# Splitting the batch loads between the SP and GpSimd queues, with full-width loads for the first six batches

A Trainium2 kernel in Tile, reviewed for correctness before it was run.

## The reference

~~~python
import numpy as np
def setup_inputs():
    batch, heads, seq_q, seq_k = 16, 8, 256, 256
    return {
        "x": np.random.randn(batch, heads, seq_q, seq_k).astype(np.float32),
        "lengths": np.random.randint(seq_k // 2, seq_k, size=batch).astype(np.int32),
    }
def reference(x: np.ndarray, lengths: np.ndarray) -> np.ndarray:
    batch, heads, seq_q, seq_k = x.shape
    result = np.zeros_like(x)
    for b in range(batch):
        length = lengths[b]
        masked = x[b, :, :, :length].copy()
        masked = masked - np.max(masked, axis=-1, keepdims=True)
        exp_masked = np.exp(masked)
        result[b, :, :, :length] = exp_masked / np.sum(exp_masked, axis=-1, keepdims=True)
    return result.astype(np.float32)
import numpy as _np_drawn
_drawn = setup_inputs
def setup_inputs():
    _np_drawn.random.seed(256373062)
    return _drawn()
~~~

## The kernel before

This version passed the check below.

~~~python
from contextlib import ExitStack
import concourse.bass as bass
import concourse.tile as tile
from concourse import bass_utils, mybir
from concourse._compat import with_exitstack
F32 = mybir.dt.float32
BF16 = mybir.dt.bfloat16
I32 = mybir.dt.int32
ALU = mybir.AluOpType
EXP = mybir.ActivationFunctionType.Exp
SP = mybir.EngineType.SP
DVE = mybir.EngineType.DVE
ACT = mybir.EngineType.Activation
@with_exitstack
def kernel_body(
    ctx: ExitStack,
    tc: tile.TileContext,
    x: bass.AP,
    lengths: bass.AP,
    out: bass.AP,
):
    nc = tc.nc
    P = nc.NUM_PARTITIONS
    batch, heads, seq_q, seq_k = x.shape
    rows = heads * seq_q
    assert rows % P == 0
    nt = rows // P
    half = nt // 2
    x_f = x.rearrange("b h q k -> b (h q) k").rearrange("b (p t) k -> b p t k", p=P)
    out_f = out.rearrange("b h q k -> b (h q) k").rearrange("b (p t) k -> b p t k", p=P)
    slots = min(12, batch)
    ahead = min(6, batch)
    widths = [160, 168, 176, 184, 192, 200, 208]
    low = widths[0]
    mid = seq_k // 2
    pool = ctx.enter_context(tc.tile_pool(name="all", bufs=1))
    psum = ctx.enter_context(tc.tile_pool(name="psum", bufs=1, space=bass.MemoryType.PSUM))
    xt = pool.tile([P, slots, nt, seq_k], F32, name="xt")
    word64 = pool.tile([1, batch], mybir.dt.int64, name="word64")
    word = word64.bitcast(I32)
    len_b = pool.tile([1, batch], BF16, name="len_b")
    ones = pool.tile([1, P], BF16, name="ones")
    len_f = psum.tile([P, batch], F32, name="len_f")
    len_s = pool.tile([P, batch], F32, name="len_s")
    iota_i = pool.tile([P, seq_k], I32, name="iota_i")
    iota_h = pool.tile([P, seq_k], F32, name="iota_h")
    cap = pool.tile([P, 4, seq_k], F32, name="cap")
    row_sum = pool.tile([P, batch, nt], F32, name="row_sum")
    inv_sum = pool.tile([P, batch, nt], F32, name="inv_sum")
    warm = pool.tile([P, 1], F32, name="warm")
    with tc.tile_critical(no_gpsimd_drain=True):
        sem = lambda n: ctx.enter_context(nc.semaphore(n))
        s_word = sem("s_word")
        s_ones = sem("s_ones")
        s_lenb = sem("s_lenb")
        s_lenf = sem("s_lenf")
        s_ld = [sem(f"s_ld{b}") for b in range(batch)]
        early = batch - slots
        s_st = [sem(f"s_st{b}") for b in range(early)] + [sem("s_st")] * slots
        s_iota = sem("s_iota")
        s_fill = sem("s_fill")
        s_v = sem("s_v")
        s_min = sem("s_min")
        s_exp = sem("s_exp")
        s_out = sem("s_out")
        def length(engine, b):
            return nc.values_load(
                word[0:1, 2 * b : 2 * b + 1],
                engines=[engine],
                skip_runtime_bounds_check_because="compared with constants, never an address",
            )
        def narrow(b, w):
            nc.sync.dma_start(
                out=xt[:, b % slots, :, :w], in_=x_f[b, :, :, :w]
            ).then_inc(s_ld[b], 16)
        def pick(v, b, ws):
            if len(ws) == 1:
                narrow(b, ws[0])
                return
            m = (len(ws) - 1) // 2
            with nc.sync.If(v <= ws[m]):
                pick(v, b, ws[: m + 1])
            with nc.sync.Else():
                pick(v, b, ws[m + 1 :])
        narrow(0, seq_k)
        nc.scalar.dma_start(out=word64, in_=lengths[None, :]).then_inc(s_word, 16)
        nc.sync.wait_ge(s_word, 16)
        for b in range(1, ahead):
            nc.sync.wait_ge(s_fill, b)
            pick(length(SP, b), b, [low, seq_k])
        for b in range(batch):
            nc.sync.wait_ge(s_out, b + 1)
            nc.sync.dma_start(out=out_f[b], in_=xt[:, b % slots]).then_inc(s_st[b], 16)
            n = b + ahead
            if n < batch:
                if n < slots:
                    nc.sync.wait_ge(s_fill, n)
                else:
                    nc.sync.wait_ge(s_st[n - slots], 16)
                pick(length(SP, n), n, widths + [seq_k])
        nc.sync.wait_ge(s_st[-1], 16 * slots)
        nc.gpsimd.memset(ones, 1.0).then_inc(s_ones, 1)
        nc.gpsimd.iota(
            iota_i, pattern=[[1, seq_k]], base=0, channel_multiplier=0
        ).then_inc(s_iota, 1)
        for b in range(1, slots):
            nc.gpsimd.memset(xt[:, b, :, low:], 0.0).then_inc(s_fill, 1)
        nc.tensor.wait_ge(s_ones, 1)
        nc.tensor.wait_ge(s_lenb, 1)
        nc.tensor.matmul(len_f, lhsT=ones, rhs=len_b, start=True, stop=True).then_inc(s_lenf, 1)
        v = 0
        def step(ins):
            nonlocal v
            v += 1
            ins.then_inc(s_v, 1)
        nc.vector.wait_ge(s_iota, 1)
        step(nc.vector.tensor_scalar(out=iota_h, in0=iota_i, scalar1=0.5, scalar2=None, op0=ALU.add))
        nc.vector.wait_ge(s_word, 16)
        nc.vector.tensor_copy(out=len_b, in_=word[:, ::2]).then_inc(s_lenb, 1)
        nc.vector.wait_ge(s_lenf, 1)
        step(nc.vector.tensor_copy(out=len_s, in_=len_f))
        nc.vector.wait_ge(s_v, v)
        def make_cap(b):
            step(
                nc.vector.tensor_scalar(
                    out=cap[:, b % 4, :],
                    in0=iota_h,
                    scalar1=len_s[:, b : b + 1],
                    scalar2=-1.0e30,
                    op0=ALU.subtract,
                    op1=ALU.mult,
                )
            )
            return v
        cap_at = {b: make_cap(b) for b in range(2)}
        def clip(b, lo, hi):
            t = xt[:, b % slots]
            return nc.vector.tensor_tensor(
                out=t[:, :, lo:hi],
                in0=t[:, :, lo:hi],
                in1=cap[:, b % 4, None, lo:hi].to_broadcast([P, nt, hi - lo]),
                op=ALU.min,
            )
        def mask(b):
            if b + 1 < batch and b + 1 not in cap_at:
                cap_at[b + 1] = make_cap(b + 1)
            v_len = length(DVE, b)
            nc.vector.wait_ge(s_v, cap_at[b])
            nc.vector.wait_ge(s_ld[b], 16)
            with nc.vector.If(v_len < mid):
                clip(b, 0, mid)
            clip(b, mid, seq_k).then_inc(s_min, 1)
        mask(0)
        for b in range(batch):
            if b + 1 < batch:
                mask(b + 1)
            t = xt[:, b % slots]
            for h in range(2):
                s = slice(h * half, (h + 1) * half)
                nc.vector.wait_ge(s_exp, 2 * b + h + 1)
                step(nc.vector.reciprocal(out=inv_sum[:, b, s], in_=row_sum[:, b, s]))
                nc.vector.wait_ge(s_v, v)
                ins = nc.vector.tensor_tensor(
                    out=t[:, s, :],
                    in0=t[:, s, :],
                    in1=inv_sum[:, b, s, None].to_broadcast([P, half, seq_k]),
                    op=ALU.mult,
                )
            ins.then_inc(s_out, 1)
        nc.scalar.activation(out=warm, in_=nc.const_aps.tensor(0.0, (P, 1), F32), func=EXP)
        for first, last in ((0, slots), (slots, batch)):
            with nc.Fori(first, last, 1, engines=[ACT]) as i:
                nc.scalar.wait_ge(s_min, i + 1)
                slot = i - first
                for j in range(nt):
                    e = xt[:, bass.ds(slot, 1), j, :]
                    ins = nc.scalar.activation(
                        out=e,
                        in_=e,
                        func=EXP,
                        accum_out=row_sum[:, bass.ds(i, 1), j],
                    )
                    if (j + 1) % half == 0:
                        ins.then_inc(s_exp, 1)
_INS = ['x', 'lengths']
_OUTS = [((16, 8, 256, 256), 'float32')]
def kernel(**inputs):
    import numpy as _np
    import concourse.bacc as _bacc
    import concourse.tile as _tile
    from concourse import mybir as _mybir
    from concourse.bass_utils import run_bass_kernel_spmd as _run
    nc = _bacc.Bacc("TRN2", target_bir_lowering=False, num_devices=1)
    arrays, args = {}, []
    for name in _INS:
        a = _np.ascontiguousarray(inputs[name])
        if a.dtype.kind in "iu":
            a = a.astype(_np.int64)
        arrays[f"in_{name}_dram"] = a
        args.append(nc.dram_tensor(f"in_{name}_dram", a.shape, _mybir.dt.from_np(a.dtype), kind="ExternalInput").ap())
    for i, (shape, dtype) in enumerate(_OUTS):
        dt = _mybir.dt.from_np(_np.dtype(dtype))
        args.append(nc.dram_tensor(f"out_{i}_dram", shape, dt, kind="ExternalOutput").ap())
    with _tile.TileContext(nc) as tc:
        kernel_body(tc, *args)
    r = _run(nc, [arrays], core_ids=[0])
    got = tuple(r.results[0][f"out_{i}_dram"] for i in range(len(_OUTS)))
    return got[0]
~~~

## The change

The kernel computes a length-masked softmax for 16 batches through 12 SBUF slots. This version loads the first `ahead` batches at full width at once, without waiting for the lengths or for any fill. From batch 6 on, GpSimd reads each length and issues a narrow load when one of `widths` suffices, while SP issues the full-width load only for lengths above 208. GpSimd can therefore run ahead of SP's store loop, and the fills for slots 1 to 5 are no longer needed.

~~~diff
--- before.py
+++ after.py
@@ -10,8 +10,9 @@
 EXP = mybir.ActivationFunctionType.Exp
 SP = mybir.EngineType.SP
 DVE = mybir.EngineType.DVE
 ACT = mybir.EngineType.Activation
+POOL = mybir.EngineType.Pool
 @with_exitstack
 def kernel_body(
     ctx: ExitStack,
     tc: tile.TileContext,
@@ -68,44 +69,54 @@
                 word[0:1, 2 * b : 2 * b + 1],
                 engines=[engine],
                 skip_runtime_bounds_check_because="compared with constants, never an address",
             )
-        def narrow(b, w):
-            nc.sync.dma_start(
+        def narrow(engine, b, w):
+            engine.dma_start(
                 out=xt[:, b % slots, :, :w], in_=x_f[b, :, :, :w]
             ).then_inc(s_ld[b], 16)
         def pick(v, b, ws):
             if len(ws) == 1:
-                narrow(b, ws[0])
+                if ws[0] < seq_k:
+                    narrow(nc.gpsimd, b, ws[0])
                 return
             m = (len(ws) - 1) // 2
-            with nc.sync.If(v <= ws[m]):
+            with nc.gpsimd.If(v <= ws[m]):
                 pick(v, b, ws[: m + 1])
-            with nc.sync.Else():
+            with nc.gpsimd.Else():
                 pick(v, b, ws[m + 1 :])
-        narrow(0, seq_k)
+        narrow(nc.sync, 0, seq_k)
         nc.scalar.dma_start(out=word64, in_=lengths[None, :]).then_inc(s_word, 16)
+        for b in range(1, ahead):
+            narrow(nc.sync, b, seq_k)
         nc.sync.wait_ge(s_word, 16)
-        for b in range(1, ahead):
-            nc.sync.wait_ge(s_fill, b)
-            pick(length(SP, b), b, [low, seq_k])
         for b in range(batch):
             nc.sync.wait_ge(s_out, b + 1)
             nc.sync.dma_start(out=out_f[b], in_=xt[:, b % slots]).then_inc(s_st[b], 16)
             n = b + ahead
             if n < batch:
                 if n < slots:
-                    nc.sync.wait_ge(s_fill, n)
+                    nc.sync.wait_ge(s_fill, n - ahead + 1)
                 else:
                     nc.sync.wait_ge(s_st[n - slots], 16)
-                pick(length(SP, n), n, widths + [seq_k])
+                v = length(SP, n)
+                with nc.sync.If(v > widths[-1]):
+                    narrow(nc.sync, n, seq_k)
         nc.sync.wait_ge(s_st[-1], 16 * slots)
         nc.gpsimd.memset(ones, 1.0).then_inc(s_ones, 1)
         nc.gpsimd.iota(
             iota_i, pattern=[[1, seq_k]], base=0, channel_multiplier=0
         ).then_inc(s_iota, 1)
-        for b in range(1, slots):
+        for b in range(ahead, slots):
             nc.gpsimd.memset(xt[:, b, :, low:], 0.0).then_inc(s_fill, 1)
+        nc.gpsimd.wait_ge(s_word, 16)
+        for n in range(ahead, batch):
+            if n < slots:
+                nc.gpsimd.wait_ge(s_fill, n - ahead + 1)
+            else:
+                nc.gpsimd.wait_ge(s_st[n - slots], 16)
+            v = length(POOL, n)
+            pick(v, n, widths + [seq_k])
         nc.tensor.wait_ge(s_ones, 1)
         nc.tensor.wait_ge(s_lenb, 1)
         nc.tensor.matmul(len_f, lhsT=ones, rhs=len_b, start=True, stop=True).then_inc(s_lenf, 1)
         v = 0
~~~

## The check

The check is the build for the chip, then a run in the instruction-level simulator with its race detector on. The run must end, and the outputs must be finite and agree with the reference within bounds. The ways it can end:

A. it passes
B. a data race: two accesses to the same memory (SBUF, PSUM or DRAM) that nothing orders, a PSUM bank conflict among them
C. a semaphore race: a wait that different increments can meet, or an increment or clear that is not ordered with a wait and can change what the wait sees
D. deadlock or hang: instructions wait on each other for ever, whether the build finds the cycle, the simulator stops, or the run times out
E. NaN or inf turns up in an output or on the way
F. wrong values: finite, but they differ from the reference by more than the check allows
G. a read of memory that was never written or still holds another tile's data, or an access out of bounds
H. the build refuses the kernel: no space, an operand or instruction that the hardware rules do not allow, or a check of the builder such as low-precision accumulation
I. the chip stops the program with an error

## The review, before the run

**Exactly one load per batch.** This is the largest risk, since two engines now decide separately.
- SP loads batch n only under `nc.sync.If(v > widths[-1])`, that is v > 208.
- GpSimd walks [160, 168, 176, 184, 192, 200, 208, 256]. Its rightmost path tests `v <= 208`, and its last leaf emits nothing because of `if ws[0] < seq_k`.
- Length 208 goes to GpSimd and 209 to SP. The conditions are complementary, so `s_ld[n]` rises by 16 once and `nc.vector.wait_ge(s_ld[b], 16)` has one possible cause per run.
- Batches 0 to 5 are loaded by SP only, because both later loops start at `ahead`.

**`s_fill`.** `range(ahead, slots)` gives six memsets for slots 6 to 11. The waits `n - ahead + 1` run from 1 for n=6 to 6 for n=11. All increments come from GpSimd in order. Both possible issuers wait, so a load that overlaps columns 160 and up of its slot follows the memset on either path.

**Unwritten bytes.** Slots 0 to 5 first receive all 256 columns. Slots 6 to 11 have columns 160 to 255 zeroed and at least 0 to 159 loaded. No column is read before a write. Batches 12 to 15 reuse slots 0 to 3, where columns past w hold finite old results. The `ALU.min` with `cap` drives those to about -5e29 or lower, and Exp gives 0.

**Slot reuse.** Batches 12 to 15 wait on `s_st[n - slots]`, that is `s_st[0]` to `s_st[3]`. Each is a separate semaphore raised by one store. The store follows `s_out`, which follows the last multiply, so the DVE and ACT accesses to the slot are ordered too. GpSimd running ahead touches only fresh slots until n=12.

**Progress.** GpSimd needs `s_word`, its own fills and the first four stores, none of which depends on a later GpSimd load. A long batch n is issued by SP after `s_out` reaches n-5. DVE first needs it in `mask(n)` at trip n-1, by which time `s_out` can reach n-1. For n=12, SP at b=6 waits for store 0, issued long before. No cycle was found.

**Lengths.** `word` is written once by the ACT-queue DMA. SP and GpSimd each wait for `s_word` at 16 before `length`. DVE is unchanged.

**Python names.** `v` now briefly holds a register value, but `v = 0` precedes `step` and every DVE count. `pick` takes `v` as a parameter. Nothing leaks.

**GpSimd DMA limits.** There is no cast and no transpose. One load is 128 x 16 runs of 640 to 832 bytes, about 129 descriptors per engine. Six back to back are about 774. At 16 bytes each that is about 12 KiB, if each engine's ring has one partition's 16 KiB of scratch. The Trainium skill's DMA page ("DMA: Bandwidth & Descriptors") says a GpSimd DMA posts all 16 increments whatever its shape, so the 16-count wait holds for both issuers.

**Space.** `xt` takes 192 KiB per partition and the rest under 9 KiB, against about 208 KiB usable with the descriptor scratch reserved. Nothing was enlarged.

**End of the critical section.** `no_gpsimd_drain=True` now covers GpSimd DMAs. Each is waited for by DVE through `s_ld`, and the final stores by SP through `s_st[-1]`, so none is in flight at the end.

**Numerics.** The maths is unchanged: Exp without max subtraction on normal data, fp32 sums, and masked columns exactly zero.

**Least trusted place.** It is the pairing of `pick` on GpSimd with the SP `If`. One `s_ld[n]` is named by increments on a software queue and a hardware queue, and the last `nc.gpsimd.Else()` has an empty body. At run time only one increment fires and an empty branch is harmless, so only a static rule of the builder could object.

Chances: A 74, B 4, C 6, D 4, E 1, F 2, G 2, H 6, I 1.

Forecast: A.

## The result

The version passed the check. It also gave the right result on a Trainium2 chip.

## An earlier try

An earlier version of this change failed with a data race:

~~~text
RaceCondition: Single-core race (core 0)
WRITE(xt_61) without proper synchronization with prior op WRITE(xt_61) which is Pool instruction #9, but this WRITE is only synchronized with Pool instructions through #7. The current op is SDMA packets on HWDGE queue of SP (qSPDynamicHW) engines 0,1,2,3,4,5,6,7,8,9,10,11,12,13,14,15 (#8 on engine 0).
Prior Instruction I-203 :  PL Memset out=[dt.float32@xt_61_set+28832:[[49152, 128], [256, 16], [1, 96]]] mode=Const constant=0  update:S[s_fill]++1
Current Instruction I-100 :  SP DMACopy out=[dt.float32@xt_61_set+28672:[[49152, 128], [1, 4096]]] in=[dt.float32@in_x_dram_set+3670016:[[4096, 128], [1, 4096]]] queue=qSPDynamicHW mode=Copy oob_is_err=True cce_op=AluOpType.bypass single_packet=False ant_dge_precooked=True  update:S[s_ld7]+=16
~~~

From that version to this one:

~~~diff
--- before.py
+++ after.py
@@ -94,7 +94,9 @@
             nc.sync.dma_start(out=out_f[b], in_=xt[:, b % slots]).then_inc(s_st[b], 16)
             n = b + ahead
             if n < batch:
-                if n >= slots:
+                if n < slots:
+                    nc.sync.wait_ge(s_fill, n - ahead + 1)
+                else:
                     nc.sync.wait_ge(s_st[n - slots], 16)
                 v = length(SP, n)
                 with nc.sync.If(v > widths[-1]):
~~~

## Which parts matter

Each of these was run through the same check:

- the change without its part at lines 97 to 100 (from `nc.sync.wait_ge(s_fill, n)`) of the kernel before: was refused by the build ("AssertionError: Expecting 1 register for engine Pool, found [], valid engines are [SP] /   line 214, in kernel: kernel_body(tc, *args) /   line 101, in kernel_body: pick(length(SP, n), n, widths + [seq_k])")
- the change without its part at lines 106 to 108 (from `for b in range(1, slots):`) of the kernel before: failed with a data race ("RaceCondition: Single-core race (core 0) / WRITE(xt_61) without proper synchronization with prior op WRITE(xt_61) which is Pool instruction #8, but this WRITE is only synchronized with Pool instructions through #4. The current op is SDMA packets on HWDGE queue of SP (qSPDynamicHW) engines 0,1,2,3,4,5,6,7,8,9,10,11,12,13,14,15 (#1 on engine 0). / Prior Instruction I-208 :  PL Memset out=[dt.float32@xt_61_set+4256:[[49152, 128], [256, 16], [1, 96]]] mode=Const constant=0  update:S[s_fill]++1")

## Why

**Full-width SP loads against the fills.** Slots 6 to 11 have columns 160 to 255 zeroed by GpSimd, and SP may write all 256 columns of the same slot. The order comes from `nc.sync.wait_ge(s_fill, n - ahead + 1)`.

The fill loop is `range(ahead, slots)`, so slot 6 is the first increment and slot 11 the sixth. The waits run from 1 to 6 and name the right memset each time.

The earlier try decides this place. In it SP had a wait between the store and the load only when `n >= slots`, and the run failed with a data race. The memset offset 28832 is 7 x 4096 + 160, which is slot 7, column 160. The other write starts at 28672, which is slot 7, column 0, and updates `s_ld7`.

The report says SP was synchronised with Pool only through #7, while the memset is #9. The likely reading is that SP reached back to the iota through `s_out` and DVE's wait on `s_iota`, but to no fill. The added wait closes that gap.

**Early loads against the fills.** Batches 1 to 5 are now loaded by SP at full width with no wait. That is safe only because the fills start at `ahead` and leave slots 1 to 5 alone.

The run that kept the old `range(1, slots)` shows the slip. It raced on memset offset 4256, which is 4096 + 160, so slot 1. SP was then synchronised with Pool only through #4, while that memset is #8. That run also lacked the GpSimd load loop, but the race came first, so it shows nothing about the loop.

**The register and the branch on one engine.** `pick` now branches with `nc.gpsimd.If`, so the length must be loaded for Pool, as `v = length(POOL, n)` does. Keeping `pick(length(SP, n), n, widths + [seq_k])` was refused by the build: "Expecting 1 register for engine Pool, found [], valid engines are [SP]". Because it stopped there, the old wait `s_fill >= n` was never exercised. With only six increments it could not be met from n = 7 on (not run).

**One load per batch.** SP loads when `v > widths[-1]`, which is above 208. GpSimd's tree loads at 208 and below, and its 256 leaf emits nothing. The two conditions are complementary, so `s_ld[n]` gets 16 exactly once. An overlap would give two writers of one slot, and a gap would leave DVE waiting (neither was seen: the run without the GpSimd loop stopped at a race first).

**Narrow loads.** For batches 6 to 11, a load of 168 to 208 columns overlaps the memset of its slot. GpSimd waits on `s_fill` before issuing it, although the memset is its own. Dropping that wait was not run.

**Slot reuse.** Batches 12 to 15 wait on `s_st[0]` to `s_st[3]` at 16, on whichever engine issues. Each has a single store. That store follows `s_out`, which follows the last multiply. Columns past the load width keep finite softmax results, which `ALU.min` with `cap` drives to -5e29 or lower, and Exp makes them zero.

**Not settled.** The shown check uses one seeded set of lengths. Branches those lengths do not take rest on reading alone. Each race report names one conflict, so it does not show that there were no others.

## On a chip

The version also gave the right result on a Trainium2 chip, but whether that run used other lengths is not shown. The Trainium skill's "Debugging Trainium Hangs" says too many descriptors for the SBUF carveout on the Pool queue can hang. Nothing shown says whether the simulator models that, and the chip run speaks only for the loads it issued.

## The review in hindsight

The forecast was right. The step that the earlier try bears out was the `s_fill` count: six memsets for slots 6 to 11, waits of 1 to 6, and the remark that "both possible issuers wait". The earlier try failed exactly where the SP side lacked that wait.

The review also noted that batches 0 to 5 are loaded by SP only and that slots 0 to 5 first receive all 256 columns. It did not say that the early loads are safe from a race because the fills begin at `ahead`. It used the new range for counting and for unwritten bytes, while the run with the old range raced on slot 1.

It named the pairing of GpSimd's `pick` with the SP `If` on one `s_ld[n]` as the least trusted place. The check accepted that pairing, while the failures among the shown runs lay in the fills and in the register's engine. The descriptor estimate was hedged and no run above confirms the figure.

## What to carry to other kernels

When loads move to another engine or start earlier, list every other read and write of the same bytes, memsets and stores included, and find the wait on each engine that may now issue the load. If a loop of increments gets a new start, recompute every wait on that semaphore from the new first trip. A length that steers a branch must be loaded into a register of the engine that branches. Where two engines share one load by a condition, check at the boundary value that exactly one of them issues it.
